# A change to a kernel

A Trainium2 kernel in raw Bass. Each change is traced through the code before it is run; then its result is given, and at the end why.

## The inputs

From the reference program:

~~~python
D_MODEL = 1024
BATCH = 1
SEQ = 1024
DEPTH = 1
DEC_BATCH = 8
DEC_SEQ = 8
PAST_LEN = 2048
PAGE_SIZE = 128
GLA_HEADS = 4
GLA_DK = 128
GLA_DV = 256
GLA_RANK = 16
GLA_TAU = 16.0
GLA_CHUNK = 64
SWA_HEADS = 16
SWA_KV_HEADS = 2
SWA_GROUP = SWA_HEADS // SWA_KV_HEADS
SWA_HEAD_DIM = 64
WINDOW = 128
SWA_BLOCK = WINDOW
PEER_HEADS = 8
PEER_NKEYS = 128
PEER_N_EXPERTS = PEER_NKEYS * PEER_NKEYS
PEER_QDIM = 256
PEER_HALF = PEER_QDIM // 2
PEER_TOPK = 16
PEER_BLOCK = 256
EPS = 1e-6
GLA_QK = GLA_HEADS * GLA_DK
GLA_V = GLA_HEADS * GLA_DV
SWA_Q = SWA_HEADS * SWA_HEAD_DIM
SWA_KV = SWA_KV_HEADS * SWA_HEAD_DIM
IN_SIZES = (GLA_QK, GLA_QK, GLA_V, GLA_V, GLA_RANK, SWA_Q, SWA_KV, SWA_KV, D_MODEL, D_MODEL)
IN_WIDTH = sum(IN_SIZES)
kernel_name = "gla_swa_sink_peer_hybrid_step"
_drawn_inputs = setup_inputs
def setup_inputs(seed: int = 0) -> dict:
    key = jax.random.key(seed)
    ks = jax.random.split(key, 24)
    f32 = jnp.float32
    nrm = lambda k, shp, s: jax.random.normal(k, shp, f32) * s
    win_buf = min(WINDOW, PAST_LEN)
    return {
        "x_prompt": nrm(ks[0], (BATCH, SEQ, D_MODEL), 1.0),
        "x_sample": nrm(ks[1], (DEC_BATCH, DEC_SEQ, D_MODEL), 1.0),
        "cache_win_k": nrm(ks[2], (DEPTH, DEC_BATCH, win_buf, SWA_KV_HEADS, SWA_HEAD_DIM), 1.0),
        "cache_win_v": nrm(ks[3], (DEPTH, DEC_BATCH, win_buf, SWA_KV_HEADS, SWA_HEAD_DIM), 1.0),
        "state_gla": nrm(ks[4], (DEPTH, DEC_BATCH, GLA_HEADS, GLA_DK, GLA_DV), 1.0),
        "norm_mix": 1.0 + nrm(ks[5], (DEPTH, D_MODEL), 0.02),
        "w_in": nrm(ks[6], (DEPTH, D_MODEL, IN_WIDTH), D_MODEL ** -0.5),
        "gla_w_decay": nrm(ks[7], (DEPTH, GLA_RANK, GLA_QK), GLA_RANK ** -0.5),
        "gla_b_decay": nrm(ks[8], (DEPTH, GLA_QK), 0.1),
        "gla_norm": 1.0 + nrm(ks[9], (DEPTH, GLA_DV), 0.02),
        "swa_sinks": nrm(ks[10], (DEPTH, SWA_HEADS), 0.5),
        "w_branch_a": nrm(ks[11], (DEPTH, GLA_V, D_MODEL), GLA_V ** -0.5),
        "w_branch_b": nrm(ks[12], (DEPTH, SWA_Q, D_MODEL), SWA_Q ** -0.5),
        "w_out": nrm(ks[13], (DEPTH, D_MODEL, D_MODEL), D_MODEL ** -0.5),
        "norm_ffn": 1.0 + nrm(ks[14], (DEPTH, D_MODEL), 0.02),
        "peer_w_q": nrm(ks[15], (DEPTH, D_MODEL, PEER_HEADS * PEER_QDIM), D_MODEL ** -0.5),
        "peer_keys1": nrm(ks[16], (DEPTH, PEER_HEADS, PEER_NKEYS, PEER_HALF), PEER_HALF ** -0.5),
        "peer_keys2": nrm(ks[17], (DEPTH, PEER_HEADS, PEER_NKEYS, PEER_HALF), PEER_HALF ** -0.5),
        "peer_u": nrm(ks[18], (DEPTH, PEER_N_EXPERTS, D_MODEL), D_MODEL ** -0.5),
        "peer_v": nrm(ks[19], (DEPTH, PEER_N_EXPERTS, D_MODEL), PEER_HEADS ** -0.5),
        "norm_final": 1.0 + nrm(ks[20], (D_MODEL,), 0.02),
    }
def setup_inputs(seed=0):
    import zlib
    import numpy as np
    out = dict(_drawn_inputs(seed))
    spreads = {}
    factors = {'gla_norm': 3.549, 'swa_sinks': 8.0, 'norm_final': 8.688, 'norm_ffn': 3.212}
    for name, (base, spread) in spreads.items():
        noise = np.random.default_rng([zlib.crc32(name.encode()), seed]).standard_normal(out[name].shape)
        drawn = base * np.exp(spread * noise) if base else spread * noise
        out[name] = __import__('jax').numpy.asarray(drawn.astype(out[name].dtype))
    for name, factor in factors.items():
        out[name] = (out[name] * factor).astype(out[name].dtype)
    return out
~~~

## The kernel

This version passes the check below. Parts that the changes do not touch are left out, as marked.

~~~python
import math
from contextlib import ExitStack
import concourse.bass as bass
from concourse import mybir
F32 = mybir.dt.float32
F32R = mybir.dt.float32r
U32 = mybir.dt.uint32
ALU = mybir.AluOpType
ACT = mybir.ActivationFunctionType
AX_X = mybir.AxisListType.X
P = 128
D = 1024
KT = D // P
SEQ = 1024
SEQS = 8
STEPS = 8
NSAMP = SEQS * STEPS
TOK = SEQ + NSAMP
TILES = SEQ // P
BANK = 512
GLA_HEADS, DK, DV, RANK = 4, 128, 256, 16
SUB = 16
# ... lines 23 to 25 left out
SWA_HEADS, KV_HEADS, HD, WINDOW = 16, 2, 64, 128
GROUP = SWA_HEADS // KV_HEADS
MASKED = -1e30
HEADS, NKEYS, HALF, TOPK = 8, 128, 128, 16
# ... lines 30 to 32 left out
def wait(eng, sem, value):
    if not isinstance(value, int) or value > 0:
        eng.wait_ge(sem, value)
class Chain:
    def __init__(self, eng, sem):
        self.eng, self.sem, self.n = eng, sem, 0
    def step(self, ins):
        ins.then_inc(self.sem, 1)
        self.n += 1
# ... lines 42 to 53 left out
WIDTH = 2 * P
SMALL = RANK + 2 * KV_HEADS * HD
KV = KV_HEADS * HD
LAST = TILES
# ... lines 58 to 66 left out
        self.first, self.count = first, count
# ... lines 68 to 71 left out
        self.tiles0 = before.tiles0 + before.count if before else 0
# ... lines 73 to 93 left out
    def at(self, x):
        return self.base + self.stretch * x
# ... lines 96 to 103 left out
def merged(*streams):
    waiting = []
    for n, stream in enumerate(streams):
        place = next(stream, None)
        if place is not None:
            waiting.append((place, n, stream))
    while waiting:
        first = min(waiting, key=lambda item: item[:2])
        waiting.remove(first)
        place = next(first[2], None)
        if place is not None:
            waiting.append((max(place, first[0]), first[1], first[2]))
GROUP_TILES = 3
FEED_TILES = ((0,), (1, 2), (3, 4, 5), (6, 7, 8))
MIX_PHASES = ((0, 1, 2), (3, 4, 5), (6, 7))
FEEDS = len(FEED_TILES)
# ... lines 120 to 130 left out
def layer_stage(nc, sem, i_, o_, z_tok, z_feat, z_kv, z_kT, z_b, oa_rows, ob_cols, h_rows, xn_rows, scores):
    QSCALE = DK ** -0.5
    U_RING, V_RING = 8, 8
# ... lines 134 to 137 left out
    with ExitStack() as ctx:
        def sb(name, shape, dt=F32):
            return ctx.enter_context(nc.sbuf_tensor(name, shape, dt))
        def pb(name, shape):
            return ctx.enter_context(nc.psum_tensor(name, shape, F32))
        ident = sb("ident", [P, P])
        iota16 = sb("iota16", [P, TOPK])
        keep = sb("keep", [P, 2, P])
        S = sb("S", [P, GLA_HEADS, DV])
# ... lines 147 to 161 left out
                r.stat = sb(tag + "stat", [P, n // P, 4])
# ... lines 163 to 173 left out
        u_ring = sb("e_u_rows", [P, U_RING, D])
# ... lines 175 to 197 left out
        stat = sb("e_stat", [P, 8])
# ... lines 199 to 211 left out
        A = shared(first_fill)
        xn = [xn0, sb("e_xn1", [P, D])]
# ... lines 214 to 220 left out
        def mix_fill(r, sb):
# ... lines 222 to 229 left out
            r.sq = sb("sq", [P, KT, P])
            r.kk = sb("kk", [P, KV_HEADS, 2, P])
            r.vv = sb("vv", [P, 2, KV])
            r.mask = sb("mask", [P, 2, 2 * P])
# ... lines 234 to 240 stand in the diff
            r.kp = sb("kp", [P, 2, P])
            r.kpT = sb("kpT", [P, 2, P])
            r.scm = sb("scm", [P, 2, P])
            r.s = sb("s", [P, SWA_HEADS, 2 * P])
            r.m = sb("m", [P, 4, SWA_HEADS])
            r.e_sum = sb("e_sum", [P, SWA_HEADS])
            r.pT = sb("pT", [P, 2, 4, P])
        def sample_fill(r, sb):
            N = NSAMP
# ... lines 250 to 281 left out
        def feed_fill(r, sb):
# ... lines 283 to 292 left out
            r.s_sb = sb("f_s_sb", [P, 2, GROUP_TILES, 2 * NKEYS])
            r.stat = sb("f_stat", [P, GROUP_TILES, 4])
# ... lines 295 to 303 stand in the diff
        early_ps = [o_ps[:, 0:BANK], o_ps[:, BANK:D], tr_bank[:, :]]
        late_ps = [X[:, 0:BANK], X[:, BANK:D], O[:, 0:BANK]]
        z_ps = [O[:, BANK:D], U[:, :]]
        t_ps = [bank.rearrange("p (k n) -> p k n", k=4) for bank in z_ps]
        w_ps = [X[:, 0:BANK], X[:, BANK:D]]
        q_ps = [O[:, 0:BANK], O[:, BANK:D]]
# ... lines 310 to 321 left out
        xl_ready = sem("j_xl_ready")
# ... lines 323 to 330 left out
        z_taken = sem("j_z_taken")
        abs_done = sem("j_abs")
# ... lines 333 to 338 stand in the diff
        vv_in = sem("m_vv_in")
        vgate_in = sem("m_vgate_in")
        gate_ready = sem("m_gate_ready")
        s_done = sem("m_s_done")
        s_taken = sem("m_s_taken")
# ... lines 344 to 348 left out
        pT_ready = sem("m_pT_ready")
# ... lines 350 to 352 left out
        sc_done = sem("m_sc_done")
        kpT_ready = sem("m_kpT_ready")
        scm_ready = sem("m_scm_ready")
        su_done = sem("m_su_done")
        S_ready = sem("m_S_ready")
        o_done = sem("m_o_done")
        m_sq = sem("m_sq")
        m_rt_in = sem("m_rt_in")
        m_rt = sem("m_rt")
        oa_ready = sem("m_oa_ready")
# ... lines 363 to 365 left out
        obT_ready = sem("m_obT_ready")
# ... lines 367 to 397 left out
        f_s_done = sem("f_s_done")
# ... lines 399 to 404 stand in the diff
        picked_ready = sem("e_picked_ready")
# ... lines 406 to 416 left out
        u_got = [sem(f"e_u_got{s}") for s in range(U_RING)]
        v_got = [sem(f"e_v_got{s}") for s in range(V_RING)]
        u_used = sem("e_u_used")
# ... lines 420 to 427 left out
        sstep = sem("s_vstep")
# ... lines 429 to 453 left out
        def norm_at(g, i):
            return wo_at(g, WO_PIECES - 1, i) + 8.0
        def q_at(g, h, half):
            return norm_at(g, size(g) - 1) + 11.5 + wide(g) * (2 * h + half)
# ... lines 458 to 461 left out
        mix_at, feed_at, spans = {}, {}, [Span(0, GROUP_TILES, None, 0.0, 1.0)]
        early = spans[0]
        place = max(early.decay_x + 52.0, early.item_x[early.items_until("sq") - 1] + 14.0)
# ... lines 465 to 470 left out
        place = feed_at[1][0] + (feed_us(1) + 6.0) * feed_at[1][1]
        for g in range(2, FEEDS):
            stretch = (1.05, 1.25)[g - 2]
            spans.append(Span(GROUP_TILES * (g - 1), GROUP_TILES, spans[-1], place, stretch))
            place = spans[-1].end() + 8.0
# ... lines 476 to 482 left out
            place = feed_at[g][0] + (feed_us(g) + 6.0) * stretch
        rooms += 2 * [project_room("jb_", BLOCK)]
        def feed(g, x):
            base, stretch = feed_at[g]
            return base + stretch * x
        def mix(t, x):
            base, stretch = mix_at[t]
            return base + stretch * x
        def sample(x):
            base, stretch = sample_at
            return base + stretch * x
# ... lines 494 to 505 left out
        def at(t, h=0, k=0.0):
            if t < LAST:
                return at_slot((t * HEADS + h) * TOPK + k)
            if t == LAST:
                return at_slot(LAST * P + (h * (TOPK // 2) + k) * 1.5)
            return at_slot(LAST * P + P * 0.75 + (h * TOPK + k) * 0.5)
# ... lines 512 to 517 left out
        def slots(t):
            return TOPK // 2 if t == LAST else TOPK
# ... lines 520 to 608 left out
        def decay_at(g, j):
            return g.at(g.decay_x + 10.0 * g.blocks * j)
# ... lines 611 to 766 left out
        def project_products(pe, g, r):
# ... lines 768 to 781 left out
            def rows(start, width):
# ... lines 783 to 813 left out
        def project_decay(pe, g, r):
            for j in range(GLA_HEADS):
                yield decay_at(g, j)
                pe.wait_ge(staged, g.item0 + g.count + 2 * g.blocks)
                pe.wait_ge(j_consts, 48 * (g.index + 1))
                pe.wait_ge(xl_ready, 2 * (g.tiles0 + g.count))
                for b in range(g.blocks):
                    done = GLA_HEADS * g.blocks0 + g.blocks * j + b
                    if j:
                        pe.wait_ge(z_taken, done - g.blocks + 1)
                    pe.matmul(z_ps[b][:, 0:BLOCK], r.w_decay[:, j * DK:(j + 1) * DK], r.low[:, b * BLOCK:(b + 1) * BLOCK],
                              start=True, stop=True).then_inc(z_done, 1)
        def load_gla(sp, t):
            s = t % 2
            wait(sp, su_done, GLA_HEADS * (t - 1))
            cols = slice(t * P, (t + 1) * P)
            for dst, src in ((M.b, z_b[:, :, cols]), (M.k, z_feat[4:8, :, cols]), (M.q, z_feat[0:4, :, cols])):
                sp.dma_start(dst[:, s, :, :], src.rearrange("h p n -> p h n")).then_inc(gla_in[s], 16)
        def load_swa(sp, t):
            old, start_col, width = (1, 0, P) if t == 0 else (0, t * P - P, 2 * P)
            wait(sp, s_done, 8 * t)
            sp.dma_start(M.sq[:, :, :], z_feat[8:16, :, t * P:(t + 1) * P].rearrange("h p n -> p h n")).then_inc(swa_in, 16)
            for half in range(2):
                sp.dma_start(M.kk[half * HD:(half + 1) * HD, :, :, :].rearrange("d g a n -> d g (a n)")[:, :, old * P:],
                             z_kT[:, start_col:start_col + width].rearrange("(g d) n -> d g n", g=KV_HEADS)).then_inc(swa_in, 16)
# ... lines 839 to 875 left out
        def mix_out(sp, t):
            yield mix(t, 71.0)
            sp.wait_ge(oa_ready, t + 1)
            sp.dma_start(oa_rows[t], M.oa[:, :]).then_inc(oa_stored, 16)
            yield mix(t, 81.5)
            sp.wait_ge(obT_ready, 2 * (t + 1))
            sp.dma_start(ob_cols[t].rearrange("p (k n) -> p k n", k=KT), M.obT[:, t % GROUP_TILES, :, :]).then_inc(ob_stored, 16)
        def mix_copies(sp):
# ... lines 884 to 889 left out
                             z_kv[SEQ:TOK, new:new + KV].rearrange("(b s) c -> b s c", s=STEPS)).then_inc(out_copied, 16)
# ... lines 891 to 900 stand in the diff
            i, s = GLA_HEADS * t + h, t % 2
# ... lines 902 to 909 stand in the diff
            act.activation(M.qt[:, h % 2, :], M.qt[:, h % 2, :], ACT.Exp)
            act.activation(M.eb[:, h % 2, :], M.b[:, s, h, :], ACT.Exp)
            act.activation(M.kp[:, h % 2, :], M.b[:, s, h, :], ACT.Exp, bias=M.b[:, s, h, P - 1:P], scale=-1.0).then_inc(ex_done, 1)
        def norm_squares(act, r, t, n):
            for h in range(GLA_HEADS):
                if h == 0:
# ... lines 916 to 921 stand in the diff
        def mix_act(act, t):
# ... lines 923 to 925 left out
            for h in range(SWA_HEADS):
# ... lines 927 to 929 left out
                act.activation(M.s[:, h, :], M.s[:, h, :], ACT.Exp, bias=M.m[:, 1, h:h + 1], accum_out=M.e_sum[:, h:h + 1])
            act.activation(M.m[:, 2, :], M.m[:, 2, :], ACT.Exp).then_inc(e_done, 1)
            for h in range(GLA_HEADS):
# ... lines 933 to 939 stand in the diff
                if h == 1:
                    for k in range(SWA_HEADS):
                        yield mix(t, 51.0 + 0.1 * k)
                        if k == 0:
# ... lines 944 to 980 stand in the diff
            if kept(g):
                eng.wait_ge(oa_turned, 2 * t)
            else:
                eng.wait_ge(oa_stored, 16 * (i + 1))
        def exponents(dve, chain, t, h):
# ... lines 986 to 988 left out
            wait(dve, sc_done, i - 1)
# ... lines 990 to 993 left out
        def rescale(dve, chain, t, h):
# ... lines 995 to 999 left out
            wait(dve, o_done, i - 1)
            chain.step(dve.scalar_tensor_tensor(out=M.qt[:, h % 2, :], in0=M.qt[:, h % 2, :], scalar=EXP_CLAMP,
                                                in1=M.q[:, s, h, :], op0=ALU.min, op1=ALU.mult))
            chain.step(dve.tensor_tensor(M.qb[:, h % 2, :], M.q[:, s, h, :], M.eb[:, h % 2, :], ALU.mult))
            dve.tensor_tensor(M.kp[:, h % 2, :], M.k[:, s, h, :], M.kp[:, h % 2, :], ALU.mult).then_inc(kq_ready, 1)
# ... lines 1005 to 1011 stand in the diff
            dve.scalar_tensor_tensor(out=S[:, h, :], in0=S[:, h, :], scalar=M.eb[:, h % 2, P - 1:P],
                                     in1=update(h), op0=ALU.mult, op1=ALU.add).then_inc(S_ready, 1)
        def gate_of(r, t):
            return r.gate if t == TILES else hold[:, 1, t % GROUP_TILES, :]
        def gate_norm(dve, r, t, n):
# ... lines 1017 to 1021 left out
            dve.tensor_tensor(gate[0:n, :].rearrange("p (h e) -> p h e", h=GLA_HEADS),
# ... lines 1023 to 1029 stand in the diff
            chain.link(dve.reciprocal(r.stat[0:n, 3, :], r.stat[0:n, 2, :]))
# ... lines 1031 to 1037 stand in the diff
            last.then_inc(oa_ready, 1)
        def mix_dve(dve, chain, t):
            yield mix(t, 0.0)
            exponents(dve, chain, t, 0)
            if t == 0:
                dve.memset(M.kk[:, :, 0, :], 0.0).then_inc(zeroed, 1)
                dve.memset(M.vv[:, 0, :], 0.0).then_inc(zeroed, 1)
            yield mix(t, 2.6)
            exponents(dve, chain, t, 1)
            if mix_first(t):
                dve.wait_ge(m_consts, 64 * (mix_phase(t) + 1))
            for i in range(SWA_HEADS // 2):
                yield mix(t, 6.0 + 2.2 * i)
                dve.wait_ge(s_done, 8 * t + i + 1)
                if i == 0:
                    chain.settle()
                for j in range(2):
                    h = 2 * i + j
                    last = dve.tensor_tensor_reduce(M.s[:, h, :], score_pair(i, j), M.mask[:, 0 if t == 0 else 1, :],
                                                    HD ** -0.5, M.sinks[:, h:h + 1], ALU.add, ALU.max, M.m[:, 0, h:h + 1])
                    if j == 0:
                        chain.step(last)
                last.then_inc(s_taken, 1)
            yield mix(t, 24.5)
            dve.wait_ge(s_taken, 8 * (t + 1))
            chain.step(dve.tensor_scalar(M.m[:, 1, :], M.m[:, 0, :], -1.0, None, ALU.mult))
            dve.tensor_tensor(M.m[:, 2, :], M.sinks[:, :], M.m[:, 0, :], ALU.subtract).then_inc(neg_ready, 1)
            yield mix(t, 25.0)
            rescale(dve, chain, t, 0)
            yield mix(t, 27.5)
# ... lines 1068 to 1100 left out
            yield mix(t, 66.0)
            norm_out(dve, chain, M, t, P)
# ... lines 1103 to 1126 stand in the diff
                yield mix(t, 4.5 + 2.2 * i)
                if i == 0:
                    if t == 0:
# ... lines 1130 to 1136 stand in the diff
                for j in range(2):
                    half = j * HD
                    last = pe.matmul(score_pair(i, j), M.sq[half:half + HD, i, :],
                                     M.kk[half:half + HD, 2 * i // GROUP, :, :].rearrange("d a n -> d (a n)"),
                                     start=True, stop=True)
                last.then_inc(s_done, 1)
            for h in range(GLA_HEADS):
                yield mix(t, (28.0, 36.8, 45.0, 56.6)[h])
                if h == 0:
                    pe.wait_ge(gla_in[t % 2], 48 * (t // 2 + 1))
                    pe.wait_ge(staged, held_by(t, "v"))
                    pe.wait_ge(s_taken, 8 * (t + 1))
                gla_scores(pe, t, h)
                yield mix(t, (32.0, 41.0, 53.4, 59.6)[h])
                gla_out(pe, t, h)
                yield mix(t, (35.4, 43.2, 55.0, 61.2)[h])
                gla_update(pe, t, h)
            for i in range(SWA_HEADS // 2 + 1):
                yield mix(t, 64.0 + 1.8 * i)
                if i == 0:
# ... lines 1157 to 1166 stand in the diff
                    n = i - 1
                    pe.wait_ge(pT_ready, 8 * t + n + 1)
                    if n == 4:
                        pe.wait_ge(obT_ready, 2 * t + 1)
# ... lines 1171 to 1177 stand in the diff
                    elif n == 7:
                        last.then_inc(ob_done, 1)
        HEADS0, PAIRS0 = GLA_HEADS * TILES, 8 * TILES
# ... lines 1181 to 1186 left out
        def sample_loads(sp):
            r, cols = N_, slice(SEQ, TOK)
            yield sample(-4.0)
            sp.wait_ge(oa_stored, 16 * (TILES - FEED_TILES[KEPT][0]))
            sp.wait_ge(ob_stored, 16 * (TILES - FEED_TILES[KEPT][0]))
            sp.wait_ge(S_ready, HEADS0)
# ... lines 1193 to 1266 left out
        def sample_dve(dve, chain):
# ... lines 1268 to 1290 left out
            for h in range(GLA_HEADS):
# ... lines 1292 to 1303 left out
                if h == 2:
                    dve.wait_ge(n_ins, 16 * 11)
                    dve.tensor_copy(r.sq_seq[:, :, :, :], r.sq[:, :, :].rearrange("d h (b s) -> d b h s", s=STEPS)).then_inc(n_sq_ready, 1)
                if h == 3:
                    gate_norm(dve, r, TILES, N)
                for seq in range(SEQS):
                    yield sample(22.0 * h + 15.5 + 0.7 * seq)
                    if seq == 0:
                        dve.wait_ge(o_done, HEADS0 + h + 1)
                    dve.wait_ge(su_done, HEADS0 + SEQS * h + seq + 1)
                    dve.scalar_tensor_tensor(out=r.st[:, h % 2, seq, :], in0=r.st[:, h % 2, seq, :],
                                             scalar=r.last_e[:, h % 2, seq:seq + 1], in1=state_place(seq),
                                             op0=ALU.mult, op1=ALU.add).then_inc(S_ready, 1)
            yield sample(90.5)
            norm_mean(dve, r, TILES, N)
            yield sample(92.5)
            norm_out(dve, chain, r, TILES, N)
            for seq in range(SEQS):
                yield sample(97.0 + 0.5 * seq)
                if seq == 0:
                    dve.wait_ge(s_done, PAIRS0 + 1)
                tensor, at_col = score_place(seq)
                chain.step(dve.tensor_tensor_reduce(r.s[:, seq, :], tensor[:, at_col:at_col + KEYS], r.mask[:, :], HD ** -0.5,
                                                    r.sink[:, :], ALU.add, ALU.max, r.m[:, 0, seq:seq + 1]))
            yield sample(101.3)
            chain.settle()
            chain.step(dve.tensor_scalar(r.m[:, 1, :], r.m[:, 0, :], -1.0, None, ALU.mult))
            dve.tensor_tensor(r.m[:, 2, :], r.sink[:, :].to_broadcast([P, SEQS]), r.m[:, 0, :], ALU.subtract).then_inc(neg_ready, 1)
            yield sample(107.5)
            dve.wait_ge(e_done, TILES + 1)
            chain.link(dve.tensor_tensor(r.m[:, 3, :], r.e_sum[:, :], r.m[:, 2, :], ALU.add))
            chain.link(dve.reciprocal(r.m[:, 3, :], r.m[:, 3, :]))
            dve.tensor_tensor(r.s[:, :, :], r.s[:, :, :], r.m[:, 3, :].unsqueeze(2).to_broadcast([P, SEQS, KEYS]),
                              ALU.mult).then_inc(p_ready, 1)
        def sample_pe(pe):
            r, N = N_, NSAMP
            for h in range(GLA_HEADS):
                vh = r.v[0:N, h * DV:(h + 1) * DV]
                yield sample(22.0 * h + 5.5)
                pe.wait_ge(kq_ready, HEADS0 + h + 1)
                if h:
                    pe.wait_ge(scm_ready, HEADS0 + h)
# ... lines 1346 to 1351 stand in the diff
                pe.wait_ge(scm_ready, HEADS0 + h + 1)
                pe.wait_ge(n_st_in, 16 * (h + 1))
                pe.matmul(O[0:N, h * DV:(h + 1) * DV], r.scm[:, :], vh, start=True, stop=False)
# ... lines 1355 to 1357 left out
                last.then_inc(o_done, 1)
                for seq in range(SEQS):
                    yield sample(22.0 * h + 14.7 + 0.7 * seq)
                    if h or seq >= 2:
                        pe.wait_ge(S_ready, HEADS0 + SEQS * h + seq - 1)
                    pe.matmul(state_place(seq), r.kpm[:, seq, :], vh, start=True, stop=True).then_inc(su_done, 1)
            yield sample(92.0)
            pe.wait_ge(S_ready, HEADS0 + SEQS * GLA_HEADS)
# ... lines 1366 to 1383 left out
            for seq in range(SEQS):
# ... lines 1385 to 1388 left out
                for g in range(KV_HEADS):
                    for j in range(2):
                        rows = lambda t: t[:, seq, g * HD:(g + 1) * HD].rearrange("k (h s) -> k h s", s=STEPS)[:, j:GROUP:2, :]
# ... lines 1392 to 1536 left out
        def feed_residual(dve, g):
            for c in range(WO_PIECES):
                for i in range(size(g)):
# ... lines 1540 to 1544 left out
                    cols = slice(c * WIDTH, (c + 1) * WIDTH)
                    dve.tensor_tensor(room(g).hs[:, i, cols], room(g).hs[:, i, cols], merge_ps(g)[item % 2][:, 0:WIDTH], ALU.add).then_inc(h_ready, 1)
        def feed_norm_dve(dve, chain, g):
            for i in range(size(g)):
# ... lines 1549 to 1557 left out
                dve.scalar_tensor_tensor(out=room(g).xn[:, n % 2, :], in0=room(g).hs[:, i, :], scalar=room(g).stat[:, i, 3:4],
                                         in1=room(g).g_ffn[:, :], op0=ALU.mult, op1=ALU.mult).then_inc(f_xn_ready, 1)
        def feed_turn(pe, g):
            for what in range(1 if kept(g) else 0, 2):
                for i in range(size(g)):
                    n, row = turns_before(g) + own_turns(g) * what + i, first_tile(g) + i
                    yield feed(g, norm_at(g, i) + 7.0 if what else oa_at(g, i))
                    if what:
                        pe.wait_ge(f_xn_ready, row + 1)
                        src = room(g).xn[:, row % 2, :]
# ... lines 1568 to 1573 stand in the diff
                            k = 4 * c + j
                            last = pe.transpose(query_ps(g)[c][:, j * P:(j + 1) * P], src[:, k * P:(k + 1) * P], ident[:, :])
# ... lines 1576 to 1638 left out
        def feed_scores(pe, g):
            for h in range(HEADS):
                for half in range(2):
# ... lines 1642 to 1646 left out
                    wait(pe, f_s_taken, n)
                    for i in range(size(g)):
                        last = pe.matmul(score_ps(g)[:, i, :], room(g).q_sb[:, half, i * P:(i + 1) * P], room(g).keys[:, 2 * h + half, :],
                                         start=True, stop=True)
# ... lines 1651 to 1656 stand in the diff
                g = feed_of(t)
                yield max(unit_at(2 * q - 4) + 2.0 if q >= 2 else 0.0, scored(g, h + 1))
# ... lines 1659 to 1663 left out
        def expert_rows(sp):
            for t in range(LAST + 1):
# ... lines 1666 to 1669 left out
                wait(sp, u_used, P * (t - 1))
                sp.dma_start(xn[t % 2][:, :], xn_rows[t * P:(t + 1) * P, :]).then_inc(xn_in[t % 2], 16)
# ... lines 1672 to 1684 left out
        def _(sp):
            streams = []
# ... lines 1687 to 1698 left out
        def _(pool):
# ... lines 1700 to 1710 left out
            def u_gather(t, h, k):
                count = P * t + h * slots(t) + k
# ... lines 1713 to 1716 left out
            def v_gather(t, i):
                count = P * t + i
# ... lines 1719 to 1746 left out
        def expert_act(act):
            for t in range(LAST + 1):
                lanes = tokens(t) // 32
                yield at(t, 6, 5.5 if t < LAST else 3.3)
                act.wait_ge(gate_in, t + 1)
                act.activation(gate[:, :, :], gate[:, :, :], ACT.Exp).then_inc(gate_exp, 1)
                yield at(t + 1, 0, 0.2)
                act.wait_ge(u_used, P * t + HEADS * slots(t))
                n = HEADS * slots(t)
                act.activation(dots[:, t % 2, 0:n], dots[:, t % 2, 0:n], ACT.Gelu).then_inc(gelu_done, 1)
                yield at(t + 1, 0, 3)
                act.wait_ge(w_turned, t + 1)
                act.activation(wT[:, 0:tokens(t)], tr[:, 1, 0:tokens(t)], ACT.Copy).then_inc(wT_ready, 1)
                for part in range(32 // LANE):
                    yield at(t + 1, 0, 3.2 + 2.6 * part) if part < 2 else v_at(t, lanes * LANE * (part - 1)) + 4.0 * SLOT_US
                    if part == 0:
                        act.wait_ge(wT_ready, t + 1)
                    if t == 0 and part == 0:
                        act.wait_ge(pstep, 3)
                    if part >= 2:
                        act.wait_ge(v_used, zero_used(t, part - 2))
                    elif t:
                        act.wait_ge(v_used, zero_used(t - 1, part + 2))
                    act.activation(zw[:, part % 2, 0:lanes, 31:31 + 32 * LANE:32],
                                   wT[:, 0:tokens(t)].rearrange("p (j c) -> p j c", c=32)[:, :, LANE * part:LANE * (part + 1)],
                                   ACT.Copy).then_inc(z_ready, 1)
        def finish_act(act):
            for t in range(LAST + 1):
                n = tokens(t)
                yield done_at(t) + 4.0
                act.wait_ge(y_sum, t + 1)
                wait(act, y_stored, 16 * t)
                act.activation(yo[0:n, :], hy[0:n, :], ACT.Square, accum_out=stat[0:n, 0:1]).then_inc(out_sq, 1)
                yield done_at(t) + 8.0
                act.wait_ge(out_ms, t + 1)
                act.activation(stat[0:n, 2:3], stat[0:n, 1:2], ACT.Sqrt).then_inc(out_rt, 1)
        @block.scalar
        def _(act):
            act.wait_ge(made, 5)
            streams = []
            for g, r in zip(spans, rooms):
                streams += [project_norm_act(act, g, r), project_turn_act(act, g, r), project_high(act, g, r),
                            project_take(act, g, r), project_decay_act(act, g, r)]
            streams += [mix_turn_act(act, t) for t in range(TILES) if kept(feed_of(t))]
# ... lines 1791 to 1797 stand in the diff
            rows = (A.s_sb[:, h, 0, :] if fresh else sc[:, q % 2, h % 2, :]).rearrange("p (s n) -> p s n", s=2)
            yield
            if fresh:
                dve.wait_ge(f_s_taken, 2 * (h + 1))
# ... lines 1802 to 1906 left out
        def expert_dve(dve, chain):
# ... lines 1908 to 1913 left out
            for t in range(LAST + 1):
                for h in range(HEADS):
# ... lines 1916 to 1919 left out
                    for k in range(slots(t)):
                        count = P * t + h * slots(t) + k
                        yield at(t, h, k)
                        if h == 0 and k == 0:
# ... lines 1924 to 1930 stand in the diff
                            next(picks, None)
                        if k % 2 and k > 1 - (t == LAST):
                            next(gating, None)
# ... lines 1934 to 1939 left out
        def finish_dve(dve, chain):
            for t in range(LAST + 1):
# ... lines 1942 to 1945 left out
                for c in range(2):
                    cols = slice(c * BANK, (c + 1) * BANK)
# ... lines 1948 to 1962 left out
        def _(dve):
            chain, side = Chain(dve, vstep), Chain(dve, sstep)
            dve.wait_ge(made, 5)
            streams = []
# ... lines 1967 to 1989 left out
        def expert_sums(pe):
            for t in range(LAST + 1):
                lanes = tokens(t) // 32
                for c in range(32):
# ... lines 1994 to 1999 left out
                    first, hot_col = P * t + lanes * c, 32 * at_c + 31 - c
                    for half in range(2):
                        cols = slice(half * BANK, (half + 1) * BANK)
# ... lines 2003 to 2023 left out
        def sem(name):
            if name not in named:
                named[name] = ctx.enter_context(nc.semaphore(name))
            return named[name]
# ... lines 2028 to 2051 left out
    gq, gk, gv, gg, glr, sq, sk, ga, gb = 0, 512, 1024, 2048, 3072, 3088, 4112, 4368, 5392
# ... lines 2053 to 2059 left out
    window = np.concatenate([np.where(key > token, 0.0, MASKED), np.where(key <= token, 0.0, MASKED)], 1)
    first = np.concatenate([np.full((P, P), MASKED), window[:, P:]], 1)
    step = np.arange(P)[:, None] % STEPS
    late = np.arange(WINDOW + STEPS)[None, :]
    samp = np.where((late > step) & (late <= WINDOW + step), 0.0, MASKED)
    row, col = np.arange(NSAMP)[:, None], np.arange(NSAMP)[None, :]
# ... lines 2066 to 2102 left out
~~~

## The check

Each version is built for the chip and then run in the instruction-level simulator with its race detector on. The run must end, and the outputs must be finite and agree with the reference within bounds. A version can fail by a data race, a semaphore race, a deadlock, NaN or inf, wrong values, a read of memory that it has not written, or a refusal by the build. The simulator fills memory that was never written with NaN and refuses most reads of bytes that still belong to an earlier tile. The race detector takes semaphore waits and drains, with what follows from them, as order. Queue order serves between TensorE's matmuls and transposes, except in the row-tile case below; on another engine it does not order a compute instruction's write after an earlier compute instruction's read, whatever the distance. It also counts as data races, when nothing orders them, two engines on one PSUM bank and 32-partition quadrant, reads included; two matmuls from different row tiles of one tiling mode into one bank and quadrant; and two Pool instructions in which different Q7 cores both read or both write the same 16 partitions, the cores being counted from each operand's start partition. A wait on an engine's compute instruction covers its earlier compute instructions. Most reads of SBUF or PSUM bytes last written under another tensor's name are refused, padding included.

## Change 1, to the kernel above

~~~diff
--- before.py
+++ after.py
@@ -234,7 +234,8 @@
             r.causal = sb("causal", [P, P])
             r.sinks = sb("sinks", [P, SWA_HEADS])
             r.rel = sb("rel", [P, 2, SUBS, P])
-            r.oa = r.rel[:, 0, :, :].rearrange("p j n -> p (j n)")
+            r.squares = r.rel[:, 0, :, :].rearrange("p j n -> p (j n)")
+            r.oa = sb("oa", [P, D])
             r.qt = sb("qt", [P, 2, P])
             r.qb = sb("qb", [P, 2, P])
             r.eb = sb("eb", [P, 2, P])
@@ -295,9 +296,9 @@
         M, N_ = shared(mix_fill), shared(sample_fill)
         F = shared(feed_fill)
         A.oaT, A.obT = M.oaT, M.obT
-        X = pb("X", [P, D])
-        O = pb("O", [P, D])
-        U = pb("U", [P, BANK])
+        stage_ps = pb("X", [P, 5 * BANK])
+        X, O, U = stage_ps[:, 0:D], stage_ps[:, D:2 * D], stage_ps[:, 2 * D:2 * D + BANK]
+        xn_ps = stage_ps[:, 3 * BANK:5 * BANK]
         o_ps = pb("e_o_ps", [P, D])
         tr_bank = pb("e_tr", [P, BANK])
         tr = tr_bank[:, 0:2 * P].rearrange("p (s n) -> p s n", s=2)
@@ -333,6 +334,7 @@
         b_ready = sem("j_b")
         b_stored = sem("j_b_stored")
         m_consts = sem("m_consts")
+        o_taken = sem("m_o_taken")
         zeroed = sem("m_zeroed")
         gla_in = [sem(f"m_gla_in{s}") for s in range(2)]
         swa_in = sem("m_swa_in")
@@ -399,6 +401,7 @@
         f_s_taken = sem("f_s_taken")
         s_stored = [sem(f"f_s_stored{s}") for s in range(2)]
         consts = sem("e_consts")
+        xn_put = sem("e_xn_put")
         sc_in = [sem(f"e_sc_in{s}") for s in range(2)]
         xn_in = [sem(f"e_xn_in{s}") for s in range(2)]
         hy_in = sem("e_hy_in")
@@ -891,10 +894,19 @@
             yield mix(TILES - 1, 68.0)
             sp.wait_ge(S_ready, GLA_HEADS * TILES)
             sp.dma_start(o_["ps"].rearrange("h d e -> d h e"), S[:, :, :]).then_inc(out_copied, 16)
+        ps_a, ps_b, ps_c = X[:, 0:BANK], X[:, BANK:D], O[:, 0:BANK]
         def score_pair(i, j):
-            return (X, O)[i % 2][:, j * BANK:j * BANK + 2 * P]
+            return (ps_a, ps_b)[j][:, (i % 2) * 2 * P:(i % 2 + 1) * 2 * P]
         def update(h):
-            return U[:, (h % 2) * DV:(h % 2 + 1) * DV]
+            return ps_b[:, (h % 2) * DV:(h % 2 + 1) * DV]
+        def score_of(h):
+            return ps_a[:, (h % 2) * P:(h % 2 + 1) * P]
+        def kpT_of(h):
+            return ps_a[:, (2 + h % 2) * P:(3 + h % 2) * P]
+        def out_of(h):
+            return ps_c[:, (h % 2) * DV:(h % 2 + 1) * DV]
+        def turn_ps(i):
+            return (ps_a, ps_c)[i % 2]
         def exp_at(h):
             return (4.0, 7.0, 39.5, 47.8)[h]
         def gla_exp(act, t, h):
@@ -902,8 +914,6 @@
             act.wait_ge(rel_ready, i + 1)
             wait(act, o_done, i - 1)
             wait(act, sc_done, i - 1)
-            if h == 0 and t:
-                oa_left(act, t)
             for j in range(SUBS):
                 ref = M.b[:, s, h, j * SUB + SUB // 2:j * SUB + SUB // 2 + 1]
                 act.activation(M.rel[:, h % 2, j, :], M.b[:, s, h, :], ACT.Exp, bias=ref, scale=-1.0)
@@ -916,6 +926,15 @@
                     act.wait_ge(o_done, GLA_HEADS * (t + 1))
                 act.activation(r.oa[0:n, h * DV:(h + 1) * DV], O[0:n, h * DV:(h + 1) * DV], ACT.Square,
                                accum_out=r.stat[0:n, 0, h:h + 1]).then_inc(m_sq, 1)
+        def out_take(act, t, h):
+            act.wait_ge(o_done, GLA_HEADS * t + h + 1)
+            cols = slice(h * DV, (h + 1) * DV)
+            if h == 0 and t:
+                oa_left(act, t)
+            act.activation(M.oa[:, cols], out_of(h), ACT.Copy)
+            if h == 0:
+                act.wait_ge(sc_done, GLA_HEADS * t + 1)
+            act.activation(M.squares[:, cols], out_of(h), ACT.Square, accum_out=M.stat[:, 0, h:h + 1]).then_inc(o_taken, 1)
         def norm_root(act, r, t, n):
             act.wait_ge(m_rt_in, t + 1)
             act.activation(r.stat[0:n, 2, :], r.stat[0:n, 1, :], ACT.Sqrt).then_inc(m_rt, 1)
@@ -933,7 +952,9 @@
                 yield mix(t, (34.5, 42.3, 53.5, 60.0)[h])
                 act.wait_ge(sc_done, GLA_HEADS * t + h + 1)
                 wait(act, su_done, GLA_HEADS * t + h - 1)
-                act.activation(M.kpT[:, h % 2, :], X[:, BANK + h * P:BANK + (h + 1) * P], ACT.Copy).then_inc(kpT_ready, 1)
+                act.activation(M.kpT[:, h % 2, :], kpT_of(h), ACT.Copy).then_inc(kpT_ready, 1)
+                yield mix(t, (35.0, 43.0, 55.2, 61.4)[h])
+                out_take(act, t, h)
                 if h < 2:
                     yield mix(t, exp_at(h + 2))
                     gla_exp(act, t, h + 2)
@@ -944,37 +965,35 @@
                             act.wait_ge(r_ready, t + 1)
                         scaled = act.activation(M.s[:, k, :], M.s[:, k, :], ACT.Copy, scale=M.m[:, 3, k:k + 1])
                     scaled.then_inc(p_ready, 1)
-            yield mix(t, 62.5)
-            norm_squares(act, M, t, P)
             yield mix(t, 65.0)
             norm_root(act, M, t, P)
             for i in range(SWA_HEADS // 2):
                 yield mix(t, 66.5 + 1.8 * i)
                 act.wait_ge(pT_ps, 8 * t + i + 1)
-                act.activation(M.pT[:, i % 2, :, :], X[:, (i % 2) * BANK:(i % 2 + 1) * BANK].rearrange("p (a n) -> p a n", a=4),
-                               ACT.Copy).then_inc(pT_ready, 1)
+                act.activation(M.pT[:, i % 2, :, :], turn_ps(i).rearrange("p (a n) -> p a n", a=4), ACT.Copy).then_inc(pT_ready, 1)
                 if i in (4, 7):
                     half = i // 7
                     yield mix(t, 66.5 + 1.8 * i + (0.6, 2.2)[half])
                     act.wait_ge((ob_half, ob_done)[half], t + 1)
                     act.wait_ge(oa_ready, t + 1)
-                    act.activation(M.obT[:, t % GROUP_TILES, 4 * half:4 * half + 4, :], U[:, :].rearrange("p (k n) -> p k n", k=4),
+                    act.activation(M.obT[:, t % GROUP_TILES, 4 * half:4 * half + 4, :], ps_b.rearrange("p (k n) -> p k n", k=4),
                                    ACT.Copy).then_inc(obT_ready, 1)
         def mix_turn_act(act, t):
             g, i, cols = group_place(t)
             for c in range(2):
-                yield mix(t, 73.0 + 1.2 * c)
+                yield mix(t, 80.5 + 1.0 * c)
                 act.wait_ge(oa_turned, 2 * t + c + 1)
-                act.activation(M.oaT[:, t % GROUP_TILES, 4 * c:4 * c + 4, :], q_ps[c].rearrange("p (k n) -> p k n", k=4), ACT.Copy
+                act.activation(M.oaT[:, t % GROUP_TILES, 4 * c:4 * c + 4, :], turn_ps(c).rearrange("p (k n) -> p k n", k=4), ACT.Copy
                                ).then_inc(oa_taken, 1)
         def mix_turn(pe, t):
             g, i, cols = group_place(t)
-            yield mix(t, 71.2)
-            pe.wait_ge(oa_ready, t + 1)
             for c in range(2):
+                yield mix(t, 78.6 + 1.0 * c)
+                pe.wait_ge(oa_ready, t + 1)
+                pe.wait_ge(pT_ready, 8 * t + 7 + c)
                 for j in range(4):
                     k = 4 * c + j
-                    last = pe.transpose(q_ps[c][:, j * P:(j + 1) * P], M.oa[:, k * P:(k + 1) * P], ident[:, :])
+                    last = pe.transpose(turn_ps(c)[:, j * P:(j + 1) * P], M.oa[:, k * P:(k + 1) * P], ident[:, :])
                 last.then_inc(oa_turned, 1)
         def oa_left(eng, t):
             g, i, cols = group_place(t - 1)
@@ -1005,7 +1024,7 @@
         def masked(dve, t, h):
             i = GLA_HEADS * t + h
             dve.wait_ge(sc_done, i + 1)
-            dve.tensor_tensor(M.scm[:, h % 2, :], X[:, h * P:(h + 1) * P], M.causal[:, :], ALU.mult).then_inc(scm_ready, 1)
+            dve.tensor_tensor(M.scm[:, h % 2, :], score_of(h), M.causal[:, :], ALU.mult).then_inc(scm_ready, 1)
         def advance(dve, t, h):
             i = GLA_HEADS * t + h
             dve.wait_ge(su_done, i + 1)
@@ -1023,7 +1042,10 @@
                               gate[0:n, :].rearrange("p (h e) -> p h e", h=GLA_HEADS),
                               r.gn[0:n, :].unsqueeze(1).to_broadcast([n, GLA_HEADS, DV]), ALU.mult).then_inc(gate_ready, 1)
         def norm_mean(dve, r, t, n):
-            dve.wait_ge(m_sq, GLA_HEADS * (t + 1))
+            if t == TILES:
+                dve.wait_ge(m_sq, GLA_HEADS)
+            else:
+                dve.wait_ge(o_taken, GLA_HEADS * (t + 1))
             dve.tensor_scalar(r.stat[0:n, 1, :], r.stat[0:n, 0, :], 1.0 / DV, EPS, ALU.mult, ALU.add).then_inc(m_rt_in, 1)
         def norm_out(dve, chain, r, t, n):
             dve.wait_ge(m_rt, t + 1)
@@ -1031,7 +1053,7 @@
             dve.wait_ge(gate_ready, t + 1)
             for h in range(GLA_HEADS):
                 cols = slice(h * DV, (h + 1) * DV)
-                last = dve.scalar_tensor_tensor(out=r.oa[0:n, cols], in0=O[0:n, cols], scalar=r.stat[0:n, 3, h:h + 1],
+                last = dve.scalar_tensor_tensor(out=r.oa[0:n, cols], in0=(O if t == TILES else r.oa)[0:n, cols], scalar=r.stat[0:n, 3, h:h + 1],
                                                 in1=gate_of(r, t)[0:n, cols], op0=ALU.mult, op1=ALU.mult)
                 if h < GLA_HEADS - 1:
                     chain.step(last)
@@ -1103,24 +1125,27 @@
         def gla_scores(pe, t, h):
             i = GLA_HEADS * t + h
             pe.wait_ge(kq_ready, i + 1)
+            if h >= 2:
+                pe.wait_ge(scm_ready, i - 1)
+                pe.wait_ge(kpT_ready, i - 1)
             for j in range(SUBS):
-                pe.matmul(X[:, h * P + j * SUB:h * P + (j + 1) * SUB], M.rel[:, h % 2, j, :],
+                pe.matmul(score_of(h)[:, j * SUB:(j + 1) * SUB], M.rel[:, h % 2, j, :],
                           M.qt[:, h % 2, j * SUB:(j + 1) * SUB], start=True, stop=True)
-            pe.transpose(X[:, BANK + h * P:BANK + (h + 1) * P], M.kp[:, h % 2, :], ident[:, :]).then_inc(sc_done, 1)
+            pe.transpose(kpT_of(h), M.kp[:, h % 2, :], ident[:, :]).then_inc(sc_done, 1)
         def gla_out(pe, t, h):
             i = GLA_HEADS * t + h
             vh = hold[:, 0, t % GROUP_TILES, h * DV:(h + 1) * DV]
             pe.wait_ge(scm_ready, i + 1)
             wait(pe, S_ready, i - GLA_HEADS + 1)
-            pe.matmul(O[:, h * DV:(h + 1) * DV], M.scm[:, h % 2, :], vh, start=True, stop=False)
-            pe.matmul(O[:, h * DV:(h + 1) * DV], M.qb[:, h % 2, :], S[:, h, :], start=False, stop=True).then_inc(o_done, 1)
+            if h >= 2:
+                pe.wait_ge(o_taken, i - 1)
+            pe.matmul(out_of(h), M.scm[:, h % 2, :], vh, start=True, stop=False)
+            pe.matmul(out_of(h), M.qb[:, h % 2, :], S[:, h, :], start=False, stop=True).then_inc(o_done, 1)
         def gla_update(pe, t, h):
             i = GLA_HEADS * t + h
             pe.wait_ge(kpT_ready, i + 1)
             pe.wait_ge(o_done, i + 1)
             wait(pe, S_ready, i)
-            if h == 0:
-                wait(pe, obT_ready, 2 * t)
             pe.matmul(update(h), M.kpT[:, h % 2, :], hold[:, 0, t % GROUP_TILES, h * DV:(h + 1) * DV], start=True, stop=True).then_inc(su_done, 1)
         def mix_pe(pe, t):
             for i in range(SWA_HEADS // 2):
@@ -1130,7 +1155,7 @@
                         pe.wait_ge(zeroed, 2)
                     pe.wait_ge(swa_in, 48 * (t + 1))
                     wait(pe, pT_ready, 8 * t)
-                    wait(pe, oa_ready, t)
+                    wait(pe, obT_ready, 2 * t)
                     if t and kept(feed_of(t - 1)):
                         pe.wait_ge(oa_taken, 2 * t)
                 wait(pe, s_taken, 8 * t + i - 1)
@@ -1157,10 +1182,11 @@
                     pe.wait_ge(p_ready, t + 1)
                     pe.wait_ge(vv_in, 16 * (t + 1))
                     pe.wait_ge(S_ready, GLA_HEADS * (t + 1))
+                    pe.wait_ge(o_taken, GLA_HEADS * (t + 1))
                 if i < SWA_HEADS // 2:
                     wait(pe, pT_ready, 8 * t + i - 1)
                     for j in range(4):
-                        last = pe.transpose(X[:, (i % 2) * BANK + j * P:(i % 2) * BANK + (j + 1) * P],
+                        last = pe.transpose(turn_ps(i)[:, j * P:(j + 1) * P],
                                             M.s[:, 2 * i + j // 2, (j % 2) * P:(j % 2 + 1) * P], ident[:, :])
                     last.then_inc(pT_ps, 1)
                 if i:
@@ -1171,7 +1197,7 @@
                     g = 2 * n // GROUP
                     for j in range(2):
                         for a in range(2):
-                            last = pe.matmul(U[j * HD:(j + 1) * HD, (n % 4) * P:(n % 4 + 1) * P], M.vv[:, a, g * HD:(g + 1) * HD],
+                            last = pe.matmul(ps_b[j * HD:(j + 1) * HD, (n % 4) * P:(n % 4 + 1) * P], M.vv[:, a, g * HD:(g + 1) * HD],
                                              M.pT[:, n % 2, 2 * j + a, :], start=(a == 0), stop=(a == 1))
                     if n == 3:
                         last.then_inc(ob_half, 1)
@@ -1346,6 +1372,7 @@
                     pe.wait_ge(S_ready, HEADS0 + SEQS * h)
                 else:
                     pe.wait_ge(n_gla_ins, 16 * 7)
+                    pe.wait_ge(u_used, row_last[1])
                 pe.matmul(X[0:N, 0:N], r.kt[:, h % 2, :], r.qt[:, h % 2, :], start=True, stop=True)
                 pe.transpose(X[0:N, BANK:BANK + P], r.kp[:, h % 2, :], ident[:, :]).then_inc(sc_done, 1)
                 yield sample(22.0 * h + 11.0)
@@ -1568,6 +1595,8 @@
                     else:
                         pe.wait_ge(oa_in[i % 2], 16 * (i // 2 + 1))
                         src = room(g).xn[:, i % 2, :]
+                    if g == 2 and what and i == 0:
+                        pe.wait_ge(u_used, row_last[0])
                     for c in range(2):
                         wait(pe, f_turn_taken, 2 * (n - 1) + c + 1)
                         for j in range(4):
@@ -1651,6 +1680,34 @@
                     last.then_inc(f_s_done, 1)
         def unit_at(u):
             return at(u // HEADS, u % HEADS)
+        def row_windows():
+            last = spans[-1]
+            return ((decay_at(spans[1], GLA_HEADS - 1) + 14.0, feed(2, norm_at(2, 0)) - 8.0),
+                    (decay_at(last, GLA_HEADS - 1) + 14.0, sample(5.5) - 8.0),
+                    (feed(FEEDS - 1, q_at(FEEDS - 1, HEADS, 0)) + 14.0, None))
+        def window_of(place):
+            return next((n for n, (first, end) in enumerate(row_windows()) if place >= first and (end is None or place < end)), None)
+        row_moves, row_move_of, row_last = [], {}, {}
+        for t in range(LAST + 1):
+            for n in range(HEADS * slots(t)):
+                place, count = at(t, n // slots(t), n % slots(t)), P * t + n
+                window = window_of(place)
+                if window is not None:
+                    if not row_moves or row_moves[-1][:2] != (window, t):
+                        row_moves.append((window, t, place, max(row_last.values(), default=0)))
+                    row_move_of[count] = len(row_moves)
+                    row_last[window] = count + 1
+        def rows_move(act):
+            for n, (window, t, place, used) in enumerate(row_moves):
+                yield place - 3.0
+                act.wait_ge(xn_in[t % 2], 16 * (t // 2 + 1))
+                wait(act, u_used, used)
+                if window < 2:
+                    act.wait_ge(z_taken, GLA_HEADS * (window + 2))
+                    act.wait_ge(xl_ready, 2 * (spans[window + 1].tiles0 + spans[window + 1].count))
+                else:
+                    act.wait_ge(f_s_taken, 2 * HEADS * FEEDS)
+                act.activation(xn_ps, xn[t % 2][:, :], ACT.Copy).then_inc(xn_put, 1)
         def score_loads(sp):
             for q in range(1, HEADS * (LAST + 1) // 2):
                 t, h = divmod(2 * q, HEADS)
@@ -1791,7 +1848,7 @@
             streams += [mix_act(act, t) for t in range(TILES)] + [sample_act(act)]
             for g in range(FEEDS):
                 streams += [feed_turn_act(act, g), feed_norm_act(act, g), feed_query_act(act, g), feed_score_act(act, g)]
-            merged(*streams, expert_act(act), finish_act(act))
+            merged(*streams, rows_move(act), expert_act(act), finish_act(act))
         def select(dve, chain, t, h):
             q, b = (HEADS * t + h) // 2, t % 2
             fresh = q == 0
@@ -1924,7 +1981,11 @@
                             dve.wait_ge(xn_in[t % 2], 16 * (t // 2 + 1))
                             wait(dve, gelu_done, t - 1)
                         dve.wait_ge(u_got[count % U_RING], 16 * (count // U_RING + 1))
-                        dve.tensor_tensor_reduce(u_ring[:, count % U_RING, :], u_ring[:, count % U_RING, :], xn[t % 2][:, :],
+                        move = row_move_of.get(count)
+                        if move is not None and row_move_of.get(count - 1) != move:
+                            dve.wait_ge(xn_put, move)
+                        rows = xn[t % 2][:, :] if move is None else xn_ps
+                        dve.tensor_tensor_reduce(u_ring[:, count % U_RING, :], u_ring[:, count % U_RING, :], rows,
                                                  1.0, 0.0, ALU.mult, ALU.add,
                                                  dots[:, t % 2, h * slots(t) + k:h * slots(t) + k + 1]).then_inc(u_used, 1)
                         for _ in range(per):
~~~

### Trace

1. Hunks in order.
- mix_fill: `M.oa` becomes its own [P, 1024] buffer; `M.squares` views `rel[:, 0]`.
- PSUM: X, O, U become slices of one five-bank tensor; `xn_ps` is its banks 3 and 4 (O's second half and U).
- New semaphores: `o_taken`, `xn_put`.
- Helpers: `score_pair` uses ps_a/ps_b by j and a half by i; `update` uses ps_b; `score_of` and `kpT_of` use ps_a; `out_of` uses ps_c; `turn_ps` uses ps_a/ps_c.
- `gla_exp` loses `oa_left`; `out_take` is new, and mix_act calls it per head in place of `norm_squares`.
- pT, obT and oaT copies and `mix_turn` move to the new banks, with new waits.
- DVE: `masked`, `norm_mean` and `norm_out` change sources and waits.
- PE: `gla_scores`, `gla_out`, `gla_update` and mix_pe change banks and waits.
- sample_pe and feed_turn wait on `u_used`.
- `rows_move` copies xn rows into `xn_ps`, which expert_dve reads behind `xn_put`.

2. PSUM size. stage_ps takes 5 banks, e_o_ps 2, e_tr 1: eight in all, the chip's eight. Each matmul output stays inside one bank: score_pair is 256 columns at 0 or 256, out_of is 256 columns, turn_ps is 512. No refusal comes from there. The SBUF growth inside mix_fill is 4 KiB per partition, and the full total cannot be formed from the printed lines.

3. Can the window scores of tile 0 collide? For i=0 PE writes ps_a[0:256] (j=0) and ps_b[0:256] (j=1), then `last.then_inc(s_done, 1)`. DVE waits `s_done, 8 * t + i + 1` = 1 and reads both. For i=1 PE writes ps_a[256:512] and ps_b[256:512]. Its only buffer wait is `wait(pe, s_taken, 8 * t + i - 1)` = 0, which is no wait at all. Thus the DVE read of pair 0 and the PE write of pair 1 have no order between them. They touch disjoint columns but the same two banks and all four quadrants. Under the old `(X, O)[i % 2][:, j * BANK:...]`, pair 0 sat in X's banks and pair 1 in O's, so they were apart. The Trainium skill (PSUM page) says that a TensorE write beside a VectorE read on one bank and quadrant collides even at disjoint columns.

4. Does any other wait close that? Within mix_pe, PE at i=1 is preceded by its i=0 waits only: `zeroed` 2, `swa_in` 48, and zero-valued ones. DVE increments `s_taken` after each pair, and PE would need value 1 before pair 1; it asks for 0. At i=2 it asks for 1 while pair 1's reads may still run; at i=7 it asks for 6 while pair 6 (value 7) may still be being read. The conflict is open on every trip from i=1 to 7. Lines 1130 to 1136 are all visible in the diff, so no hidden wait stands there.

5. The linear-attention scores, tile 0, head 0. PE writes score_of(0) = ps_a[0:128] and kpT_of(0) = ps_a[256:384], then increments sc_done to 1. DVE `masked` waits `sc_done, i + 1` = 1 and reads ps_a. ACT waits sc_done 1 and copies kpT_of(0), also from ps_a. Neither engine waits for the other. Formerly they read X's bank 0 and bank 1. Now two engines read one bank, and the check counts reads. For PE, scores(1) follows out(0) (scm_ready 1) and update(0) (kpT_ready 1), so the PE side of ps_a is ordered here.

6. out_of on ps_c. For h=0 PE increments o_done to 1; `out_take` on ACT reads ps_c[0:256] twice. For h=1 PE writes ps_c[256:512], with `if h >= 2: pe.wait_ge(o_taken, i - 1)` not applying. PE's waits scm_ready 2 and kpT_ready 1 do not cover out_take(0), which stands after the kpT copy on ACT. At h=2 the wait is o_taken 4t+1, covering head 0 but not head 1. This is another bank pair without order.

7. Does `M.squares` keep clear of live rel data? rel slot 0 holds 8 blocks of 128 columns, which makes 1024. mix_act issues, in order: kpT copy 0, out_take(0), gla_exp(2), kpT copy 1, out_take(1). gla_exp(2) fills rel[:, 0, 0:8, :]. out_take(1) then writes squares[:, 256:512] = rel[:, 0, 2:4, :]. gla_scores(2) on PE reads rel[:, 0, j, :] for all j, waiting on kq_ready 4t+3, scm_ready 4t+1 and kpT_ready 4t+1. kpT_ready 4t+2, which update(1) awaits, is incremented before out_take(1). The printed waits therefore order neither side, and if the square lands first, head 2's scores use wrong factors. The guard `if h == 0: act.wait_ge(sc_done, ...)` protects head 0 only. For h=2 and 3, o_done 4t+3 follows scores(2), so those two are safe.

8. turn_ps. Transposes for i=0 go to ps_a and for i=1 to ps_c; ACT reads pair i after pT_ps. For i=2, `wait(pe, pT_ready, 8 * t + i - 1)` asks for pair 0's copy, which is the bank reused. That closes. ps_b for the value product follows S_ready 4(t+1), so advance's reads are done; n=4 waits obT_ready 2t+1. mix_turn waits pT_ready 8t+7 and 8t+8, the last users of ps_a and ps_c.

9. `M.oa` life. out_take(0) calls `oa_left` before overwriting for t>0, and at t=0 nothing older exists. norm_out reads M.oa after m_rt t+1, which follows all four squares through o_taken and m_rt_in. That is ordered.

10. xn_ps. ACT waits the row load, earlier `u_used`, and z_taken/xl_ready or f_s_taken; DVE waits `xn_put` at the first slot of each move. The later users wait `row_last[0]` and `row_last[1]`. The window bounds rest partly on unseen places, so no fault is claimed there.

11. Weighing. Steps 3 and 4 give a PE write and a DVE read on one bank with no order, at the very first tile of the mix. Steps 5 and 6 repeat it between other engines, and step 7 adds a true overlap of bytes. All are missing orders that the detector counts whatever the timing; wrong values could follow from step 7 but rank behind. The forecast is a data race, first at the window scores' pair 1 against the reads of pair 0.

Verdict before the run: it fails with a data race (chance of passing: 4 in 100).

### Result

The version failed with a data race.

~~~text
PsumBankConflict: PSUM bank conflict (core 0): PE WRITE(X) and the earlier DVE READ(X) both use PSUM bank 0, partitions 0-31, and nothing orders them: the earlier instruction is DVE instruction #108 and engine PE is only synchronized with DVE instructions through #107.
Prior Instruction I-13450 : DVE TENSOR_TENSOR_REDUCE_ADD_MAX wait:S[s_vstep]>=19 out=[dt.float32@s_set:[[4096, 128], [1, 256]], dt.float32@m_set:[[64, 128], [1, 1]]] in=[dt.float32@X_set:[[2560, 128], [1, 256]], dt.float32@mask_set:[[512, 128], [1, 256]], dt.float32@sinks_set:[[16, 128], [1, 1]], 0.125] isa_opcode=174 verify=True op_name=TENSOR_TENSOR_REDUCE_ADD_MAX rd1_en=True subdim=0 shape=CustomDveShape.TTSS imm2=0.0 row=1 perf_max=0 stateful=False 
Current Instruction I-21700 :  PE Matmult out=[dt.float32@X_set+256:[[2560, 128], [1, 256]]] in=[dt.float32@kk_set:[[512, 64], [1, 256]], dt.float32@sq_set+128:[[1024, 64], [1, 128]]] start_tensor_calc=True stop_tensor_calc=True tile_size=(64, 128) tile_position=(0, 0) 
~~~

## Trying a fix

Step 3 found this fault: PE's pair 1 write at `X_set+256` meets DVE #108's read of pair 0, PE being synchronized only through #107. With `score_pair` kept as it is, the repair has pair i await `s_taken` 8t+i, since a pair's two row tiles, with no wait between them, take both banks; steps 5 to 7 hold and are mended too.

~~~diff
--- before.py
+++ after.py
@@ -235,5 +235,4 @@
             r.sinks = sb("sinks", [P, SWA_HEADS])
             r.rel = sb("rel", [P, 2, SUBS, P])
-            r.squares = r.rel[:, 0, :, :].rearrange("p j n -> p (j n)")
             r.oa = sb("oa", [P, D])
             r.qt = sb("qt", [P, 2, P])
@@ -932,8 +931,7 @@
             if h == 0 and t:
                 oa_left(act, t)
-            act.activation(M.oa[:, cols], out_of(h), ACT.Copy)
-            if h == 0:
-                act.wait_ge(sc_done, GLA_HEADS * t + 1)
-            act.activation(M.squares[:, cols], out_of(h), ACT.Square, accum_out=M.stat[:, 0, h:h + 1]).then_inc(o_taken, 1)
+            act.activation(M.oa[:, cols], out_of(h), ACT.Square, accum_out=M.stat[:, 0, h:h + 1]).then_inc(m_sq, 1)
+            act.wait_ge(m_sq, GLA_HEADS * t + h + 1)
+            act.activation(M.oa[:, cols], out_of(h), ACT.Copy).then_inc(o_taken, 1)
         def norm_root(act, r, t, n):
             act.wait_ge(m_rt_in, t + 1)
@@ -953,4 +951,5 @@
                 act.wait_ge(sc_done, GLA_HEADS * t + h + 1)
                 wait(act, su_done, GLA_HEADS * t + h - 1)
+                act.wait_ge(scm_ready, GLA_HEADS * t + h + 1)
                 act.activation(M.kpT[:, h % 2, :], kpT_of(h), ACT.Copy).then_inc(kpT_ready, 1)
                 yield mix(t, (35.0, 43.0, 55.2, 61.4)[h])
@@ -1044,5 +1043,5 @@
         def norm_mean(dve, r, t, n):
             if t == TILES:
-                dve.wait_ge(m_sq, GLA_HEADS)
+                dve.wait_ge(m_sq, GLA_HEADS * (t + 1))
             else:
                 dve.wait_ge(o_taken, GLA_HEADS * (t + 1))
@@ -1138,6 +1137,6 @@
             pe.wait_ge(scm_ready, i + 1)
             wait(pe, S_ready, i - GLA_HEADS + 1)
-            if h >= 2:
-                pe.wait_ge(o_taken, i - 1)
+            if h:
+                pe.wait_ge(o_taken, i)
             pe.matmul(out_of(h), M.scm[:, h % 2, :], vh, start=True, stop=False)
             pe.matmul(out_of(h), M.qb[:, h % 2, :], S[:, h, :], start=False, stop=True).then_inc(o_done, 1)
@@ -1159,5 +1158,5 @@
                     if t and kept(feed_of(t - 1)):
                         pe.wait_ge(oa_taken, 2 * t)
-                wait(pe, s_taken, 8 * t + i - 1)
+                wait(pe, s_taken, 8 * t + i)
                 for j in range(2):
                     half = j * HD
@@ -1700,5 +1699,5 @@
         def rows_move(act):
             for n, (window, t, place, used) in enumerate(row_moves):
-                yield place - 3.0
+                yield place
                 act.wait_ge(xn_in[t % 2], 16 * (t // 2 + 1))
                 wait(act, u_used, used)
~~~

Every printed reader of `ps_a` and `ps_c` finishes before the next engine enters, and squares land in `M.oa` before the copy, off live `rel`. `m_sq` again totals 36 for the sample. The new waits follow the printed places, so a cycle is unlikely. `rows_move` is issued at `place`, because three units earlier it could wait for DVE slots queued behind work that needs ACT. Bank users in left-out lines, above all of `xn_ps`, are the main risk. Chance of passing: 66 in 100.

The patched version passed the check.

The run confirms that the patched version passes as a whole; it was not run on a chip. The patch cures the fault. It gives up PE writing a window pair, or a head's `out_of`, while the previous one is read, and `squares` as a view of `rel`. No run tested a hunk alone. Moving `rows_move` from `place - 3.0` to `place` guessed at left-out timings, and the pass does not prove it necessary.

## Why change 1 failed

The rule goes by bank and 32-partition quadrant, not by column; it stands in the check and in the Trainium skill's PSUM page. Before the change, even pairs used X's two banks and odd pairs O's, so a wait trailing by one pair guarded each reuse. That page measures such overlaps raising `PSUM_COLLISION`, with colliding reads mostly returning wrong data, so a chip is exposed whenever the two overlap.

The trace in hindsight. Steps 3 and 4 decided it, and named the reported conflict: pair 1's write against pair 0's read. The result settles only that conflict.

Steps 5, 6 and 7 hold on the printed lines, but no run of the failing version reached them. The patched version has none of the three: the `kpT_of` copy waits `scm_ready`, `gla_out` waits `o_taken, i` for every h above 0, and the squares go to `M.oa` ahead of the copy instead of into a view of `rel`.

Step 2 left the SBUF total open and step 10 the window places, both resting on left-out lines. The failing version was built before it ran, so its SBUF total fitted; its failure did not settle the window places. The pass shows that the patched version builds and runs, not how wide either margin is.

To carry over. When a change packs double-buffered PSUM slots into halves of one bank, recheck each reuse wait: a wait that trails by one buffer suffices across separate banks, but not for two engines inside one bank and quadrant.
